# A change to a kernel

A Trainium2 kernel in raw Bass. Each change is traced through the code before it is run; then its result is given, and at the end why.

## The inputs

From the reference program:

~~~python
D_MODEL = 1024
BATCH = 1
SEQ = 256
DEPTH = 2
GRID_W = 64
CTX_LEN = 256
HEAD_DIM = 64
D_CONV = 512
CONV_K = 31
NA_HEADS = 8
NA_MAX_ROWS = 8
NA_COLS = 16
WA_HEADS = 8
WA_KV_HEADS = 2
WA_WINDOW = 128
WA_BLOCK = 128
ROPE_BASE = 10000.0
EPS = 1e-6
D_NA = NA_HEADS * HEAD_DIM
D_WA = WA_HEADS * HEAD_DIM
D_WA_KV = WA_KV_HEADS * HEAD_DIM
SPLIT_SIZES = (2 * D_CONV, D_CONV, D_NA, D_NA, D_NA, D_NA, D_WA, D_WA_KV, D_WA_KV, D_WA, 3 * D_MODEL)
D_IN = sum(SPLIT_SIZES)
SPLIT_POINTS = tuple(int(v) for v in np.cumsum(SPLIT_SIZES)[:-1])
SPLIT_STARTS = (0,) + SPLIT_POINTS
NSA_HEADS = 8
NSA_GROUPS = 2
CMP_BLOCK = 32
CMP_STRIDE = 16
CMP_HIDDEN = 256
SEL_BLOCK = 64
SEL_TOPK = 8
NSA_WINDOW = 512
SWA_HEADS = 8
SWA_GROUPS = 2
SWA_WINDOW = 128
FOX_HEADS = 8
FOX_GATE_BIAS = 3.0
Q_BLOCK = 128
REL_BUCKETS = 32
REL_MAX_DIST = 128
D_FF = 2816
N_BRANCH = 3
LN_EPS = 1e-5
DN_ALPHA = (2 * DEPTH) ** 0.25
DN_BETA = (8 * DEPTH) ** -0.25
W_A = NSA_HEADS * HEAD_DIM
def setup_inputs(seed=0):
    out = dict(first_inputs(seed))
    for name, value in second_inputs(seed + 1).items():
        if name != "x":
            out[name + "_2"] = value
    return out
def setup_inputs(seed=0):
    import zlib
    import numpy as np
    out = dict(_drawn_inputs(seed))
    spreads = {}
    factors = {'ctx': 3.548,
     'norm_g': 8.0,
     'b_ada': 5.718,
     'conv_b': 8.0,
     'cln_g': 8.0,
     'cln_b': 8.0,
     'na_q_norm': 8.0,
     'na_k_norm': 8.0,
     'na_rpb': 8.0,
     'wa_q_norm': 8.0,
     'wa_k_norm': 8.0,
     'wa_sink': 8.0,
     'cmp_pe_k_2': 8.0,
     'cmp_pe_v_2': 7.578,
     'cmp_k_w1_2': 3.358,
     'cmp_k_w2_2': 3.446,
     'swa_sinks_2': 8.0,
     'fox_b_f_2': 64.0,
     'b_gate_2': 64.0}
    for name, (base, spread) in spreads.items():
        noise = np.random.default_rng([zlib.crc32(name.encode()), seed]).standard_normal(out[name].shape)
        drawn = base * np.exp(spread * noise) if base else spread * noise
        out[name] = jnp.asarray(drawn.astype(out[name].dtype))
    for name, factor in factors.items():
        out[name] = (out[name] * factor).astype(out[name].dtype)
    return out
~~~

## The kernel

This version passes the check below. Parts that the changes do not touch are left out, as marked.

~~~python
from contextlib import ExitStack
import numpy as np
import concourse.bass as bass
from concourse import mybir
F32 = mybir.dt.float32
F32R = mybir.dt.float32r
ALU = mybir.AluOpType
ACT = mybir.ActivationFunctionType
AX = mybir.AxisListType
P = 128
D = 1024
KT = D // P
S = 256
DEPTH = 2
DH = 64
# ... lines 16 to 22 left out
CB = 16
HALF = CB * P // 2
RING = 4
NC_CMP = 15
CMP_T = 32
# ... lines 28 to 31 left out
A_VAL, A_GATE_IN, A_GATE, NQ, NK, NV, N_GATE, WQ, WK, WV, W_GATE, MERGE = (
    0, 512, 1024, 1536, 2048, 2560, 3072, 3584, 4096, 4224, 4352, 4864)
QA = 0
KCMP, VCMP, KSLC, VSLC, KWIN, VWIN = (512 + 128 * i for i in range(6))
GA = 1280
QB, KB, VB = 1304, 1816, 1944
# ... lines 38 to 44 stand in the diff
FFN_UP_CHUNKS = FT
FFN_DOWN_CHUNKS = FT // 2
MIX_CHUNKS = 15
CMP_CHUNKS = 4
CHUNKS1 = ADA_CHUNKS + GLU_CHUNKS + QKV_CHUNKS + 3 * (GATE_CHUNKS + MERGE_CHUNKS) + OUT_CHUNKS
# ... lines 50 to 63 left out
RUN = 5 * 31 + GRID_W
# ... lines 65 to 74 left out
        self.sem, self.n = sem, 0
def build(nc, wstream, xT, ctxT, cT, consts, vecs, rpb, rel, out):
    ctx = ExitStack()
    with ctx:
        names = {}
        def sb(name, shape, dt=F32, stack=ctx, side="left"):
            names[name] = names.get(name, 0) + 1
            if names[name] > 1:
                name = f"{name}_{names[name]}"
            return stack.enter_context(nc.sbuf_tensor(name, shape, dt, side=side))
# ... lines 85 to 87 left out
        w_hi = sb("w_hi", [P, 2, CB * P], F32R)
        w_lo = sb("w_lo", [P, 2, CB * P], F32R)
        x = sb("x", [P, KT, 2 * S])
        sb("half_line", [P, HALF_LINE])
        x_hi = sb("x_hi", [P, KT, 2 * S], F32R)
        x_lo = sb("x_lo", [P, KT, 2 * S], F32R)
# ... lines 94 to 98 left out
        def const(name, rows=P):
            a, b = CONSTS[name]
            return cst[0:rows, a:b]
# ... lines 102 to 107 left out
        chunk_done = count("chunk_done")
        acc_free = count("acc_free")
# ... lines 110 to 124 left out
        upper = count("upper")
# ... lines 126 to 131 left out
        cosined = count("cosined")
        finished = count("finished")
        stored = count("stored")
# ... lines 135 to 140 stand in the diff
            c = g0[0] + s + RING
            sp.wait_ge(split_done.sem, 2 * (c - RING + 1) + 4 * i)
            sp.wait_ge(landed[c % 2].sem, 16 * (c // 2 + i))
            sp.dma_start(ring[:, (c + 2 * i) % RING, :], wstream[c + 2 * i]).then_inc(landed[c % 2].sem, 16)
        def round_next(act, i, s):
            c = g0[0] + s + 1
            act.wait_ge(landed[c % 2].sem, 16 * (c // 2 + i + 1))
            if c > 1 or not isinstance(i, int) or i:
                act.wait_ge(chunk_done.sem, c - 1 + 2 * i)
            for half in range(2):
# ... lines 151 to 156 stand in the diff
            for half in range(2):
                rest_half(dve, c, i, half)
# ... lines 159 to 164 stand in the diff
            pairs = n // 2
            if pairs >= 4:
                lead = 0 if g0[0] else 1
# ... lines 168 to 181 left out
        def acc(s, n, at=0):
            a = 2048 * ((g0[0] + s) % 2) + at
            return psum[:, a:a + n]
        def pe_half(pe, i, s, half):
            pe.wait_ge(split_done.sem, 2 * (g0[0] + s) + 1 + half + 4 * i)
        def pe_acc(pe, i, s):
            c = g0[0] + s
            if c > 1 or not isinstance(i, int) or i:
                pe.wait_ge(acc_free.sem, c - 1 + 2 * i)
        def three(pe, o, w_cols, c, hi, lo, first, last):
            pe.matmul(o, w_hi[:, c, w_cols], hi, start=first, stop=False)
            pe.matmul(o, w_hi[:, c, w_cols], lo, start=False, stop=False)
            return pe.matmul(o, w_lo[:, c, w_cols], hi, start=False, stop=last)
        def pe_columns(pe, i, s, hi, lo, tok, kt=KT, before=None):
# ... lines 196 to 206 left out
            mm.then_inc(chunk_done.sem, 1)
        def pe_side_by_side(pe, hi, lo, before, tok=S):
            pe_acc(pe, 0, 0)
            pe_half(pe, 0, 0, 1)
            for k in range(KT):
                before(k)
                for m in range(2):
                    mm = three(pe, acc(0, tok, m * 512), slice((m * KT + k) * P, (m * KT + k + 1) * P), g0[0] % 2,
                               hi(k), lo(k), k == 0, k == KT - 1)
            mm.then_inc(chunk_done.sem, 1)
        def pe_rows(pe, i, s, tok, cols):
            pe_acc(pe, i, s)
            c = (g0[0] + s) % 2
            for t in range(tok // P):
                for k in range(KT):
                    if t == 0 and k % (KT // 2) == 0:
# ... lines 223 to 228 stand in the diff
                    mm = pe.matmul(o, hi, w_lo[:, c, w], start=False, stop=k == KT - 1)
            mm.then_inc(chunk_done.sem, 1)
        def pe_stacked(pe, i, s, o, both, first, last):
            c = (g0[0] + s) % 2
            for k in range(KT):
                if k % (KT // 2) == 0:
                    pe_half(pe, i, s, 2 * k // KT)
# ... lines 236 to 238 left out
            mm.then_inc(chunk_done.sem, 1)
# ... lines 240 to 243 left out
        def start_stage(c_in):
            with nc.Block() as block:
# ... lines 246 to 252 left out
                def _(act):
                    act.dma_start(c_in[:], cT).then_inc(loaded.sem, 16)
                    act.wait_ge(landed[0].sem, 16)
                    for half in range(2):
                        h = slice(half * HALF, (half + 1) * HALF)
                        act.activation(w_hi[:, 0, h], ring[:, 0, h], ACT.Copy).then_inc(hi_done.sem, 1)
# ... lines 259 to 261 left out
                def _(dve):
                    for half in range(2):
                        h = slice(half * HALF, (half + 1) * HALF)
                        dve.wait_ge(hi_done.sem, 1 + half)
                        dve.tensor_tensor(w_lo[:, 0, h], ring[:, 0, h], w_hi[:, 0, h].bitcast(F32),
                                          ALU.subtract).then_inc(split_done.sem, 1)
            step.n, loaded.n = 1, 16
        def mod_stage(mod, rows, layer, scratch, tables):
            b, r0, s0, lb = step.n, rooted.n, scaled_x.n, loaded.n
            b_ada = par(layer, "b_ada")
            with nc.Block() as block:
# ... lines 273 to 287 left out
                def _(act):
                    inverse_root(act, psum[:, 1024:1024 + 2 * S], rs[:], eps_col, r0)
                    if layer == 0:
                        act.wait_ge(read.sem, read.n + 1)
                        act.activation(tables[2][:], psum[0:2 * HEADS, 2048:2048 + 511], ACT.Copy).then_inc(read.sem, 1)
                @block.vector
                def _(dve):
# ... lines 295 to 304 left out
                    dve.tensor_tensor(mod[:], v[:, :, 2:4], mod[:], ALU.add).then_inc(step.sem, 1)
# ... lines 306 to 309 left out
                    dve.wait_ge(rooted.sem, r0 + 2)
                    for k in range(KT):
                        dve.tensor_tensor(scratch(k), x[:, k, :], rs[:], ALU.mult).then_inc(scaled_x.sem, 1)
# ... lines 313 to 396 left out
        def inverse_root(act, mean_square, rs, eps, done):
            act.activation(rs, mean_square, ACT.Ln, bias=eps).then_inc(rooted.sem, 1)
            act.wait_ge(rooted.sem, done + 1)
            act.activation(rs, rs, ACT.Exp, scale=-0.5).then_inc(rooted.sem, 1)
# ... lines 401 to 403 left out
        def model_norm(mod, scales, scratch):
            m0, u0, l0, s0 = mixed.n, upper.n, lower.n, scaled_x.n
# ... lines 406 to 467 left out
        def layer_norm(layer, which):
            gains, biases = par(layer, f"ln{which}_g"), par(layer, f"ln{which}_b")
            r0, s0, u0, l0 = rooted.n, scaled_x.n, upper.n, lower.n
# ... lines 471 to 510 left out
        class Attention:
# ... lines 512 to 585 left out
            def dve(self, dve, t):
# ... lines 587 to 630 left out
                if v in self.ends and self.halves:
                    pair = self.steps[v]["pair"]
                    hi, lo = self.dst(pair)
# ... lines 634 to 653 left out
            def act_exp(self, act, t):
# ... lines 655 to 668 left out
                if self.halves and v in self.ends:
                    pair = self.steps[v]["pair"]
                    hi, _lo = self.dst(pair)
                    act.wait_ge(summed.sem, self.at(summed, v))
                    act.activation(hi, self.out(pair)[:, 0:hi.shape[1]], ACT.Copy).then_inc(taken_hi.sem, 1)
        def attention_buffers(st, keys, turned_at=None, side="left"):
# ... lines 675 to 677 left out
        def merge_stage(layer, branches, y, sg, prod, op_hi, op_lo, tok, take_out, halves):
# ... lines 679 to 685 left out
            u0, l0, m0, a0, w0 = upper.n, lower.n, mixed.n, added.n, gpart.n
# ... lines 687 to 702 left out
            b0, c0, q0, r0, s0, f0 = step.n, centred.n, squared.n, rooted.n, scaled_x.n, affine.n
# ... lines 704 to 866 left out
        eps_col, ln_eps_col = consts_small[:, 0:1], consts_small[:, 1:2]
# ... lines 868 to 878 left out
        def block1(layer):
            tok = 2 * S if layer == 0 else S
            sets = tok // S
            with ExitStack() as st:
                conv_out = sb("conv_out", [P, 4, tok], stack=st)
                nq = sb("nq", [P, 4, tok], stack=st)
                wq = sb("wq", [P, 4, tok], stack=st)
                with ExitStack() as st5:
                    nk = sb("nk", [P, 4, 2 * S], stack=st5, side="right")
                    nv = sb("nv", [P, 4, 512], stack=st5, side="right")
                    def scratch_of_x(k):
                        return (nk, nv)[k // 4][:, k % 4, :]
                    with ExitStack() as st2:
                        rows = sb("rows", [4, 3 * D], stack=st2)
# ... lines 893 to 899 left out
                    wk = sb("wk", [P, 2, 2 * S], stack=st5, side="right")
                    wv = rs[:].rearrange("p (a b) -> p a b", a=4)
# ... lines 902 to 934 left out
        def glu_stage(layer, cpad, glu_gate, tok, norm, na_bias):
# ... lines 936 to 940 left out
            with nc.Block() as block:
# ... lines 942 to 950 left out
                def _(pe):
                    hi, lo = model_operand(tok)
                    for j in range(n):
# ... lines 954 to 957 left out
                        if j < 2:
                            pe.wait_ge(loaded.sem, lb + 32)
                            for h in range(4 * j, 4 * j + 4):
                                if h >= 4:
                                    pe.wait_ge(hpart.sem, p0 + h - 3)
                                rows = bass.AP(na_bias.tensor, na_bias.offset + raw + h * RUN,
# ... lines 964 to 968 left out
                def _(act):
                    norm.act(act)
                    for j in range(n):
                        if j:
                            round_next(act, j // 2, j % 2)
                        act.wait_ge(chunk_done.sem, g0[0] + j + 1)
# ... lines 975 to 1021 left out
        class Conv:
# ... lines 1023 to 1029 left out
            def taps(self, dve, first, end):
                sets = self.tok // S
                for c in range(first, end):
# ... lines 1033 to 1036 left out
                    if k == 0:
                        dve.tensor_scalar(o, src, wc, self.b[:, ct:ct + 1], ALU.mult, ALU.add
                                          ).then_inc(conv_step.sem, 1)
                    else:
                        dve.wait_ge(conv_step.sem, self.c0 + c - 3)
                        dve.scalar_tensor_tensor(out=o, in0=src, scalar=wc, in1=o, op0=ALU.mult, op1=ALU.add
                                                 ).then_inc(conv_step.sem, 1)
        def qkv_stage(layer, tok, conv, nq, nk, nv, wq, wk, wv, tmp, st):
# ... lines 1045 to 1054 stand in the diff
            here = CONV_K * 4 - Conv.LATER
            share = [0] + [t // S for _, t, _ in plan]
# ... lines 1057 to 1071 stand in the diff
                        t = plan[e][1]
                        pe.wait_ge(acc_free.sem, g0[0] + e + 1)
                        if e >= 2:
# ... lines 1075 to 1093 stand in the diff
                            mean_squares(j - 1)
                        if j - 2 in turns:
                            turn(j - 2)
                @block.scalar
                def _(act):
                    for j, (gain, t, o) in enumerate(plan):
# ... lines 1100 to 1109 stand in the diff
                            if j >= 2:
                                act.wait_ge(normed.sem, n0 + j - 1)
                            act.activation(squares_of(j), a, ACT.Square).then_inc(acc_free.sem, 1)
                        e = j - 1
# ... lines 1114 to 1121 stand in the diff
                    for a in (0, 2):
                        dve.tensor_scalar(gains[:, a:a + 1], vec[:, layer, first + a:first + a + 1], DH ** -0.5,
                                          None, ALU.mult).then_inc(read.sem, 1)
                        dve.tensor_copy(gains[:, a + 1:a + 2], vec[:, layer, first + a + 1:first + a + 2]
                                        ).then_inc(read.sem, 1)
                    for j in range(n):
                        rest_next(dve, j // 2, j % 2)
                        if j - 3 in turns:
                            m = turns.index(j - 3)
# ... lines 1131 to 1138 stand in the diff
                def _(pool):
                    def norm(e):
                        pool.wait_ge(gpart.sem, w0 + e + 1)
                        pool.wait_ge(rooted.sem, r0 + 2 * e + 2)
                        o = plan[e][2]
                        pool.tensor_tensor(o, o, squares_of(e), ALU.mult).then_inc(normed.sem, 1)
# ... lines 1145 to 1158 stand in the diff
                    cosine(2)
                    norm(3)
                    finish(2)
                    norm(4)
                    norm(5)
                    cosine(5)
                    norm(6)
                    finish(5)
                    cosine(6)
                    finish(6)
            step.n += normal
            rooted.n += 2 * normal
            gpart.n += normal
            normed.n += normal
# ... lines 1173 to 1178 stand in the diff
        def steps_of(tok, q, k, group, vals, bias, sink, pair0):
            steps = []
            for pair in range(4):
# ... lines 1182 to 1186 left out
                             bias=[bias(a, tile) if tile < 2 else const("zeros") for a in h],
# ... lines 1188 to 1224 left out
        class RelBias:
# ... lines 1226 to 1246 left out
            def dve(self, dve, part):
                dve.wait_ge(parted.sem, self.f0 + part + 1)
                for k in (range(6), range(6, 8))[part]:
                    dve.tensor_tensor(rel_bias[:, 2 * k:2 * k + 2, :], self.bank(k).rearrange("p (h k) -> p h k", h=2),
                                      const("causal" if k < 4 else "causal_band").unsqueeze(1).to_broadcast(
                                          [P, 2, 256]), ALU.add).then_inc(mixed.sem, 1)
# ... lines 1253 to 1260 left out
        def ffn_stage(layer, norm, more=True, bias=None):
# ... lines 1262 to 1266 left out
            d0, v0 = tile_done.n, updated.n
            def tile_ready(n):
                return (updated.sem, v0 + n + 1) if n < KT - 1 else (acc_free.sem, g0[0] + up + down)
            r0, h0, l0, x0 = read.n, upper.n, lower.n, affine.n
            with ExitStack() as st:
# ... lines 1272 to 1286 left out
                with nc.Block() as block:
# ... lines 1288 to 1293 left out
                    def _(pe):
                        hi, lo = (lambda k: x_hi[:, k, at:at + S]), (lambda k: x_lo[:, k, at:at + S])
# ... lines 1296 to 1337 left out
                    def _(act):
                        if norm:
                            norm.act(act)
                        def chunk(i, s):
                            if not (norm and first(i, s)):
                                round_next(act, i, s)
                            act.wait_ge(chunk_done.sem, g0[0] + s + 1 + 2 * i)
                            act.wait_ge(acc_free.sem, g0[0] + s - 1 + 2 * i)
                            act.activation(gate[:, s, :], acc(s, S), ACT.Silu).then_inc(read.sem, 1)
# ... lines 1347 to 1353 left out
                    def _(dve):
                        if norm:
                            norm.dve(dve)
                        def chunk(i, s):
                            if not (norm and first(i, s)):
                                rest_next(dve, i, s)
                            dve.wait_ge(read.sem, r0 + s + 1 + 2 * i)
# ... lines 1361 to 1371 left out
                        for n, m in enumerate(order):
                            if n < KT - 1:
                                dve.wait_ge(tile_done.sem, d0 + n + 1)
                            else:
                                dve.wait_ge(chunk_done.sem, g0[0] + up + down)
# ... lines 1377 to 1384 left out
                    def _(pool):
                        def chunk(i, s):
                            j = 2 * i + s
                            pool.wait_ge(acc_free.sem, g0[0] + s + 1 + 2 * i)
                            pool.tensor_copy(h_hi[:, j, :], hid[:, s, :]).then_inc(upper.sem, 1)
                            pool.wait_ge(upper.sem, h0 + s + 1 + 2 * i)
                            pool.tensor_tensor(h_lo[:, j, :], hid[:, s, :], h_hi[:, j, :].bitcast(F32),
                                               ALU.subtract).then_inc(lower.sem, 1)
# ... lines 1393 to 1399 left out
        def mix_stage(layer):
            with ExitStack() as st:
# ... lines 1402 to 1404 left out
                qb = (x_hi[:, 4:8, S:], x_lo[:, 4:8, S:])
                qa = [sb("qa", [P, 4, S], F32R, stack=st) for _ in range(2)]
                v_b = sb("v_b", [P, 2, 160], stack=st, side="right")
                def queries(qs):
                    return [("kk", tuple(t[:, m:m + 2, :] for t in qs), DH ** -0.5) for m in (0, 2)]
                def in_place_of(qs):
                    return lambda p: tuple(t[:, p, :] for t in qs)
                with ExitStack() as st2:
# ... lines 1413 to 1418 left out
                    with ExitStack() as st3:
                        project_and_compress(layer, [("kv", kv_cmp, 1.0), ("kd", tuple(a[:] for a in kk_sw), 1.0),
                                                     *queries(qa), ("r", v_sw[:], 1.0), ("r", v_b[:], 1.0)],
                                             layer_norm(layer, 1), kkc, vc, v_b, gates, st3)
                    qc = [sb("qc", [P, 4, S], F32R, stack=st, side="right") for _ in range(2)]
                    kkb = [sb("kkb", [P, 2, S], F32R, stack=st, side="right") for _ in range(2)]
                    fox_bias = [sb("fox_bias", [P, HEADS, P * (qt + 1)], stack=st, side="right") for qt in range(2)]
                    forget = Forget(layer, v_b, fox_bias, st)
                    bufs = attention_buffers(st, S, side="right")
# ... lines 1428 to 1434 stand in the diff
                with ExitStack() as st2:
                    y = sb("y", [P, KT, S], stack=st2)
                    sg = sb("sg", [P, 4, S], stack=st2)
                    others = Attention(other_steps(layer, (qb, qc), kkb, kkf, v_b, v_c, fox_bias),
                                       lambda pair: in_place_of((qb, qc)[pair // 4])(pair % 4), bufs,
                                       turn_bank=3072, outs=(2560, 3584), halves=True)
                    attend_and_merge(others, (qa, qb, qc), y, sg, prod, par(layer, "half_b_gate"),
                                     Moments(list(range(KT)), 1024))
        def woven(steps, halves, extra=()):
            out, done = [], 0
# ... lines 1445 to 1451 left out
        def pe_half_columns(pe, j, half, hi, lo, kt, place, middle, before=None):
# ... lines 1453 to 1464 left out
        def pe_half_rows(pe, j, t, cols, middle):
# ... lines 1466 to 1470 left out
            for k in range(KT):
# ... lines 1472 to 1474 left out
                hi, lo = x_hi[:, k, t * P:t * P + P], x_lo[:, k, t * P:t * P + P]
# ... lines 1476 to 1510 left out
        def round_ahead(act, j, half):
            c = g0[0] + j + 1
            if half == 0:
                act.wait_ge(landed[c % 2].sem, 16 * (c // 2 + 1))
                act.wait_ge(chunk_done.sem, c - 1)
# ... lines 1516 to 1530 stand in the diff
                    split = SplitSteps(pe, a)
                    for what, j, half in items:
                        if what == "step":
# ... lines 1534 to 1546 stand in the diff
                    def take(j):
                        kind, o, scale = plan[j]
                        act.wait_ge(chunk_done.sem, g0[0] + j + 1)
# ... lines 1550 to 1555 stand in the diff
                        if j and half == 0:
                            take(j - 1)
                        round_ahead(act, j, half)
# ... lines 1559 to 1561 left out
                def _(dve):
                    def take(j):
                        kind, o, scale = plan[j]
                        if kind == "kk":
# ... lines 1566 to 1571 stand in the diff
                        elif what == "extra":
                            forget.dve(dve, j)
                        else:
                            rest_behind(dve, j, half)
                            if j and half == 1:
                                take(j - 1)
# ... lines 1578 to 1583 stand in the diff
            for b in range(3):
                for h in range(2):
                    seq += [("merge", b, 2 * h), ("merge", b, 2 * h + 1), ("proj", b, h)]
# ... lines 1587 to 1589 left out
            u0, l0, a0, p0 = upper.n, lower.n, added.n, parted.n
# ... lines 1591 to 1600 left out
            with nc.Block() as block:
# ... lines 1602 to 1605 left out
                def _(pe):
                    hi, lo = model_operand(S)
                    split = SplitSteps(pe, a)
                    for what, j, half in items:
# ... lines 1610 to 1621 left out
                        elif kind == "out":
                            def y_made(k):
                                if k in (0, 4, 6) and i == 0:
                                    pe.wait_ge(lower.sem, l0 + (0, 4, 6).index(k) + 1)
# ... lines 1626 to 1629 left out
                        if half:
                            mm.then_inc(chunk_done.sem, 1)
# ... lines 1632 to 1635 left out
                def _(act):
                    def y_upper(m):
                        act.activation(x_hi[:, m, 0:S], y[:, m, :], ACT.Copy, scale=0.5).then_inc(upper.sem, 1)
                    def take(j):
                        kind, b, i = seq[j]
                        if kind == "merge":
                            act.wait_ge(chunk_done.sem, g0[0] + j + 1)
# ... lines 1643 to 1653 left out
                    def half_chunk(j, half):
# ... lines 1655 to 1657 left out
                        if (j, half) == (last_proj, 1):
                            act.wait_ge(chunk_done.sem, g0[0] + j)
# ... lines 1660 to 1664 left out
                def _(dve):
                    def y_lower(part, m):
                        dve.wait_ge(upper.sem, u0 + part + 1)
# ... lines 1668 to 1670 left out
                    def take(j):
                        kind, b, i = seq[j]
                        if kind == "out":
                            xs = x[:, 2 * i:2 * i + 2, 0:S]
                            dve.wait_ge(chunk_done.sem, g0[0] + j + 1)
                            dve.scalar_tensor_tensor(out=xs, in0=xs, scalar=DN_ALPHA,
                                                     in1=acc(j, 2 * S).rearrange("p (m t) -> p m t", m=2),
                                                     op0=ALU.mult, op1=ALU.add).then_inc(acc_free.sem, 1)
# ... lines 1679 to 1728 left out
        def project_and_compress(layer, plan, norm, kkc, vc, v_b, gates, st):
            flat = sb("flat", [P, 4, CMP_T // 2, NC_CMP], stack=st)
            sb("half_line", [P, HALF_LINE], stack=st)
            both = sb("both", [P, 2, CMP_T // 2, P], F32R, stack=st)
            rows = sb("rows", [DH, 2, 256], stack=st)
# ... lines 1734 to 1737 left out
            low, high = slice(0, DH), slice(DH, P)
            u0, rb, hb, lb, b, gb = upper.n, read.n, hpart.n, lpart.n, step.n, gpart.n
            c0, d0, s0 = copied.n, doubled.n, stored.n
            halves = [j for j, (kind, _, _) in enumerate(plan) if kind in ("kd", "kk")]
# ... lines 1742 to 1898 left out
        class Forget:
# ... lines 1900 to 1911 left out
            def dve(self, dve, part):
# ... lines 1913 to 1931 left out
                if part > 4 and part % 2:
                    for h in range(part - 5, part - 3):
                        dve.wait_ge(read.sem, self.rb + part - 3)
                        for qt in range(2):
                            nk = P * (qt + 1)
# ... lines 1937 to 1948 left out
            def pe(self, pe, part):
# ... lines 1950 to 1959 left out
                if part >= 4 and part % 2 == 0:
                    if part == 4:
                        pe.wait_ge(step.sem, self.b + 9)
                    else:
                        pe.wait_ge(mixed.sem, self.m0 + 2 * (part - 4))
# ... lines 1965 to 2018 left out
        with nc.Block() as block:
            @block.vector
            def _(dve):
                dve.wait_ge(rooted.sem, rooted.n)
                for k in range(KT):
                    dve.scalar_tensor_tensor(out=x[:, k, 0:S], in0=x[:, k, 0:S], scalar=gains[:, k:k + 1],
                                             in1=rs[:, 0:S], op0=ALU.mult, op1=ALU.mult).then_inc(scaled_x.sem, 1)
# ... lines 2026 to 2037 left out
def _cols(w, cols):
    kt = w.shape[0] // P
    return w[:, cols].reshape(kt, P, -1, P).transpose(1, 2, 0, 3).reshape(P, -1)
def _rows(w, cols):
    a = np.zeros((w.shape[0], 256), w.dtype)
    a[:, :len(cols)] = w[:, cols]
# ... lines 2044 to 2051 stand in the diff
    n = 0
    def put(a):
        nonlocal n
        out[n] = a
        n += 1
    def span(w, a, m):
        for c in range(a, a + m, 256):
            put(_cols(w, _r(c, 256)))
    def merge(w_gate, at, w_proj):
        for h in range(2):
            span(w_gate, at + 512 * h, 512)
            put(_cols(w_proj, _r(512 * h, 512)))
    for l in range(DEPTH):
        w = v["w_in"][l]
        for c in range(0, 3 * D, 256):
# ... lines 2067 to 2078 stand in the diff
        span(v["w_o"][l], 0, D)
    for l in range(DEPTH):
        def ffn(name):
            w1, w2 = v[name + "_w1_2"][l], v[name + "_w2_2"][l]
            for t in range(FT):
                put(_cols(w1, np.concatenate([_r(t * P, P), _r(D_FF + t * P, P)])))
# ... lines 2085 to 2088 left out
        for pair in ((KCMP, VCMP), (KSLC, KWIN)):
            put(_cols(w, np.concatenate([_r(c, 128) for c in pair])))
        span(w, QA, 512)
        put(_rows(w, np.concatenate([_r(VSLC, 128), _r(VWIN, 128)])))
        put(_rows(w, np.concatenate([_r(VB, 128), _r(GA, 24), _r(FC, 8)])))
        for name in ("cmp_k_w1_2", "cmp_v_w1_2"):
# ... lines 2095 to 2101 stand in the diff
            put(_rows(w, _r(VC + c, 256)))
        for b, proj in enumerate(("w_br_a_2", "w_br_b_2", "w_br_c_2")):
            merge(v["w_gate_2"][l], D * b, v[proj][l])
        span(v["w_out_2"][l], 0, D)
# ... lines 2106 to 2110 left out
    def put(l, name, a):
        s, e = VECS[name]
        out[:, l, s:e] = a
# ... lines 2114 to 2136 left out
def constants():
    out = np.zeros((P, N_CONST), np.float32)
    def put(name, a):
        s, e = CONSTS[name]
        out[:a.shape[0], s:e] = a
# ... lines 2142 to 2161 left out
    put("band", np.concatenate([np.where(abs(128 * q + p[:, None] - k[None]) <= 128, 0.0, -BIG) for q in range(2)],
                               axis=1))
# ... lines 2164 to 2167 left out
    put("cmp_mask", np.concatenate([np.where(ends[None] <= 128 * q + p[:, None], 0.0, -BIG) for q in range(2)],
                                   axis=1))
# ... lines 2170 to 2181 left out
def kernel(**inputs):
# ... lines 2183 to 2185 left out
    def tiles(a):
# ... lines 2187 to 2203 left out
~~~

## The check

Each version is built for the chip and then run in the instruction-level simulator with its race detector on. The run must end, and the outputs must be finite and agree with the reference within bounds. A version can fail by a data race, a semaphore race, a deadlock, NaN or inf, wrong values, a read of memory that it has not written, or a refusal by the build. The simulator fills memory that was never written with NaN and refuses most reads of bytes that still belong to an earlier tile.

## Change 1, to the kernel above

~~~diff
--- before.py
+++ after.py
@@ -38,7 +38,7 @@
 QC, KC, VC, FC = 2072, 2584, 3096, 3608
 ADA_CHUNKS = 12
 GLU_CHUNKS = 4
-QKV_CHUNKS = 10
+QKV_CHUNKS = 9
 GATE_CHUNKS = 2
 MERGE_CHUNKS = 6
 OUT_CHUNKS = 4
@@ -135,6 +135,7 @@
         copied = count("copied")
         doubled = count("doubled")
         g0 = [0]
+        half_empty = set()
         def load_ahead(sp, n):
             each_chunk(sp, min(n, CHUNKS + 1 - RING - g0[0]), lambda i, s: load_one(sp, i, s))
         def load_one(sp, i, s):
@@ -151,6 +152,8 @@
                 round_half(act, c, i, half)
         def round_half(act, c, i, half):
             h = slice(half * HALF, (half + 1) * HALF)
+            if isinstance(i, int) and half and c + 2 * i in half_empty:
+                h = slice(HALF, HALF + 8)
             act.activation(w_hi[:, c % 2, h], ring[:, (c + 2 * i) % RING, h], ACT.Copy).then_inc(hi_done.sem, 1)
         def rest_next(dve, i, s):
             c = g0[0] + s + 1
@@ -159,6 +162,8 @@
         def rest_half(dve, c, i, half):
             h = slice(half * HALF, (half + 1) * HALF)
             dve.wait_ge(hi_done.sem, 2 * c + 1 + half + 4 * i)
+            if isinstance(i, int) and half and c + 2 * i in half_empty:
+                h = slice(HALF, HALF + 8)
             dve.tensor_tensor(w_lo[:, c % 2, h], ring[:, (c + 2 * i) % RING, h],
                               w_hi[:, c % 2, h].bitcast(F32), ALU.subtract).then_inc(split_done.sem, 1)
         def each_chunk(eng, n, body):
@@ -223,6 +228,22 @@
                         pe_half(pe, i, s, 2 * k // KT)
                     o = acc(s, cols, t * 256)
                     w = slice(k * 256, k * 256 + cols)
+                    hi, lo = x_hi[:, k, t * P:t * P + P], x_lo[:, k, t * P:t * P + P]
+                    pe.matmul(o, hi, w_hi[:, c, w], start=k == 0, stop=False)
+                    pe.matmul(o, lo, w_hi[:, c, w], start=False, stop=False)
+                    mm = pe.matmul(o, hi, w_lo[:, c, w], start=False, stop=k == KT - 1)
+            mm.then_inc(chunk_done.sem, 1)
+        def pe_keys_and_values(pe, i, s):
+            pe_acc(pe, i, s)
+            c = (g0[0] + s) % 2
+            pe_half(pe, i, s, 0)
+            for k in range(KT):
+                three(pe, acc(s, 2 * S), slice(k * P, k * P + P), c, x_hi[:, k, :], x_lo[:, k, :], k == 0, k == KT - 1)
+            pe_half(pe, i, s, 1)
+            for t in range(2 * S // P):
+                o = acc(s, P, 512 + t * P)
+                for k in range(KT):
+                    w = slice(HALF + k * P, HALF + k * P + P)
                     hi, lo = x_hi[:, k, t * P:t * P + P], x_lo[:, k, t * P:t * P + P]
                     pe.matmul(o, hi, w_hi[:, c, w], start=k == 0, stop=False)
                     pe.matmul(o, lo, w_hi[:, c, w], start=False, stop=False)
@@ -1045,10 +1066,13 @@
             sets = tok // S
             gains = sb("gains", [P, 4], stack=st)
             sines = sb("sines", [P, 2, S], stack=st)
-            plan = [(1, 2 * S, nk[:, 0:2, :]), (1, 2 * S, nk[:, 2:4, :]), (3, 2 * S, wk[:, :, :]),
+            wk_once = sb("wk_once", [P, 1, 2 * S], stack=st)
+            plan = [(1, 2 * S, nk[:, 0:2, :]), (1, 2 * S, nk[:, 2:4, :]), (3, 2 * S, wk_once[:]),
                     (0, tok, nq[:, 0:2, 0:tok]), (0, tok, nq[:, 2:4, 0:tok]),
                     (2, tok, wq[:, 0:2, 0:tok]), (2, tok, wq[:, 2:4, 0:tok]),
-                    (None, 2 * S, nv[:, :, 0:256]), (None, 2 * S, nv[:, :, 256:512]), (None, 2 * S, wv)]
+                    (None, 2 * S, nv[:, :, 0:256]), (None, 2 * S, nv[:, :, 256:512])]
+            tiles = [o.shape[1] for _, _, o in plan]
+            KEYS = 2
             n = QKV_CHUNKS
             normal = 7
             turns = (2, 5, 6)
@@ -1057,15 +1081,23 @@
             cuts = [round(here * sum(share[:j + 1]) / sum(share)) for j in range(n + 1)]
             b, r0, w0, n0, t0, s0, f0, c0, d0 = (c.n for c in (
                 step, rooted, gpart, normed, rotated, sined, cosined, finished, read))
+            b0 = doubled.n
             def spare(e, k):
                 a = 2048 * ((g0[0] + e) % 2) + 1024
                 return psum[:, a:a + k]
             def squares_of(e):
-                return tmp[:, 2 * (e % 2):2 * (e % 2) + 2, 0:plan[e][1]]
+                return tmp[:, 2 * (e % 2):2 * (e % 2) + tiles[e], 0:plan[e][1]]
             with nc.Block() as block:
                 @block.sync
                 def _(sp):
-                    load_ahead(sp, n)
+                    for j in range(n):
+                        load_one(sp, j // 2, j % 2)
+                        if j == 5:
+                            sp.wait_ge(finished.sem, c0 + 1)
+                            for g, once in enumerate((slice(0, DH), slice(DH, P))):
+                                for both in (slice(0, DH), slice(DH, P)):
+                                    sp.dma_start(wk[both, g, :], wk_once[once, 0, :]).then_inc(doubled.sem, 16)
+                    sp.wait_ge(doubled.sem, b0 + 64)
                 @block.tensor
                 def _(pe):
                     def mean_squares(e):
@@ -1075,19 +1107,21 @@
                             pe.wait_ge(rooted.sem, r0 + 2 * (e - 2) + 1)
                             if e - 2 in turns:
                                 pe.wait_ge(sined.sem, s0 + turns.index(e - 2) + 1)
-                        for m in range(2):
+                        for m in range(tiles[e]):
                             mm = pe.matmul(spare(e, 1024)[:, m * t:m * t + t], const("head_mean"),
                                            squares_of(e)[:, m, :], start=True, stop=True)
                         mm.then_inc(step.sem, 1)
                     def turn(e):
                         pe.wait_ge(normed.sem, n0 + e + 1)
-                        for m in range(2):
+                        for m in range(tiles[e]):
                             mm = pe.matmul(spare(e, 512)[:, m * S:m * S + S], const("rotate"),
                                            plan[e][2][:, m, 0:S], start=True, stop=True)
                         mm.then_inc(rotated.sem, 1)
                     for j, (gain, t, o) in enumerate(plan):
                         if gain is None:
-                            pe_rows(pe, j // 2, j % 2, t, min(256, o.shape[2]))
+                            pe_rows(pe, j // 2, j % 2, t, 256)
+                        elif j == KEYS:
+                            pe_keys_and_values(pe, j // 2, j % 2)
                         else:
                             pe_columns(pe, j // 2, j % 2, *model_operand(t), t)
                         if 0 <= j - 1 < normal:
@@ -1100,10 +1134,12 @@
                         round_next(act, j // 2, j % 2)
                         act.wait_ge(chunk_done.sem, g0[0] + j + 1)
                         if gain is None:
-                            a = acc(j % 2, 1024).rearrange("p (t c) -> p t c", t=4)[:, :, 0:o.shape[2]]
+                            a = acc(j % 2, 1024).rearrange("p (t c) -> p t c", t=4)
                             act.activation(o, a, ACT.Copy).then_inc(acc_free.sem, 1)
                         else:
-                            a = acc(j % 2, 2 * t).rearrange("p (m t) -> p m t", m=2)
+                            a = acc(j % 2, tiles[j] * t).rearrange("p (m t) -> p m t", m=tiles[j])
+                            if j == KEYS:
+                                act.activation(wv, acc(j % 2, 512, 512).rearrange("p (t c) -> p t c", t=4), ACT.Copy)
                             act.wait_ge(read.sem, d0 + 4)
                             act.activation(o, a, ACT.Identity, scale=gains[:, gain:gain + 1]
                                            ).then_inc(gpart.sem, 1)
@@ -1114,8 +1150,8 @@
                         if 0 <= e < normal:
                             act.wait_ge(step.sem, b + e + 1)
                             t = plan[e][1]
-                            inverse_root(act, spare(e, 2 * t).rearrange("p (m t) -> p m t", m=2), squares_of(e),
-                                         eps_col, r0 + 2 * e)
+                            inverse_root(act, spare(e, tiles[e] * t).rearrange("p (m t) -> p m t", m=tiles[e]),
+                                         squares_of(e), eps_col, r0 + 2 * e)
                 @block.vector
                 def _(dve):
                     first = VECS["na_q"][0]
@@ -1131,8 +1167,9 @@
                             dve.wait_ge(rotated.sem, t0 + m + 1)
                             if m:
                                 dve.wait_ge(finished.sem, c0 + m)
-                            dve.tensor_tensor(sines[:], spare(j - 3, 2 * S).rearrange("p (m t) -> p m t", m=2),
-                                              const("sin").unsqueeze(1).to_broadcast([P, 2, S]), ALU.mult
+                            k = tiles[j - 3]
+                            dve.tensor_tensor(sines[:, 0:k], spare(j - 3, k * S).rearrange("p (m t) -> p m t", m=k),
+                                              const("sin").unsqueeze(1).to_broadcast([P, k, S]), ALU.mult
                                               ).then_inc(sined.sem, 1)
                         conv.taps(dve, cuts[j], cuts[j + 1])
                 @block.gpsimd
@@ -1145,14 +1182,14 @@
                     def cosine(e):
                         pool.wait_ge(rotated.sem, t0 + turns.index(e) + 1)
                         q = plan[e][2][:, :, 0:S]
-                        pool.tensor_tensor(q, q, const("cos").unsqueeze(1).to_broadcast([P, 2, S]), ALU.mult
+                        pool.tensor_tensor(q, q, const("cos").unsqueeze(1).to_broadcast([P, tiles[e], S]), ALU.mult
                                            ).then_inc(cosined.sem, 1)
                     def finish(e):
                         m = turns.index(e) + 1
                         pool.wait_ge(cosined.sem, f0 + m)
                         pool.wait_ge(sined.sem, s0 + m)
                         q = plan[e][2][:, :, 0:S]
-                        pool.tensor_tensor(q, q, sines[:], ALU.add).then_inc(finished.sem, 1)
+                        pool.tensor_tensor(q, q, sines[:, 0:tiles[e]], ALU.add).then_inc(finished.sem, 1)
                     norm(0)
                     norm(1)
                     norm(2)
@@ -1173,6 +1210,7 @@
             for c in (rotated, sined, cosined, finished):
                 c.n += len(turns)
             read.n += 4
+            doubled.n += 64
             used(n)
         def before_zeros(t, at, zeros):
             return bass.AP(t.tensor, t.offset + at, [list(t.ap[0]), [zeros - at, 2], [1, 256]])
@@ -1428,7 +1466,7 @@
                     near = Attention(nsa_steps(qa, kkc, kks, kkw, v_sw, vc, gates), in_place_of(qa), bufs,
                                      turn_bank=3072, outs=(512, 2560), halves=True)
                     attend_and_project(near, forget, [
-                        *queries(qb), ("kk", (kkb[0][:], kkb[1][:]), 1.0), *queries(qc),
+                        *queries(qb), ("kd", (kkb[0][:], kkb[1][:]), 1.0), *queries(qc),
                         ("kk", (kkf[0][:, 0:2, :], kkf[1][:, 0:2, :]), 1.0),
                         ("kk", (kkf[0][:, 2:4, :], kkf[1][:, 2:4, :]), 1.0),
                         ("r", v_c[:, 0:4:2, :], 1.0), ("r", v_c[:, 1:4:2, :], 1.0)])
@@ -1516,15 +1554,28 @@
             round_half(act, c, 0, half)
         def attend_and_project(a, forget, plan):
             n = len(plan)
-            u0 = upper.n
-            halves = [j for j, (kind, _, _) in enumerate(plan) if kind == "kk"]
+            u0, c0, d0 = upper.n, copied.n, doubled.n
+            halves = [j for j, (kind, _, _) in enumerate(plan) if kind in ("kk", "kd")]
+            KEYS = 2
+            half_empty.add(g0[0] + KEYS)
+            low, high = slice(0, DH), slice(DH, P)
             items = woven(a.length, 2 * n, [(e, 2 * e + 1) for e in range(forget.PARTS)])
             def result(j):
                 return acc(j, 512).rearrange("p (m t) -> p m t", m=2)
             with nc.Block() as block:
                 @block.sync
                 def _(sp):
-                    load_ahead(sp, n)
+                    for j in range(n):
+                        load_one(sp, j // 2, j % 2)
+                        if j == KEYS + 2:
+                            sp.wait_ge(upper.sem, u0 + halves.index(KEYS) + 1)
+                            sp.wait_ge(copied.sem, c0 + 2)
+                            sp.wait_ge(acc_free.sem, g0[0] + KEYS + 1)
+                            for part in plan[KEYS][1]:
+                                t = part.bitcast(F32)
+                                sp.dma_start(t[high, 0, :], t[low, 0, :]).then_inc(doubled.sem, 16)
+                                sp.dma_start(t[low, 1, :], t[high, 1, :]).then_inc(doubled.sem, 16)
+                    sp.wait_ge(doubled.sem, d0 + 64)
                 @block.tensor
                 def _(pe):
                     hi, lo = model_operand(S)
@@ -1534,13 +1585,13 @@
                             split.step(j)
                         elif what == "extra":
                             forget.pe(pe, j)
-                        else:
+                        elif (j, half) != (KEYS, 1):
                             kind, o, _ = plan[j]
                             if kind == "r":
                                 mm = pe_half_rows(pe, j, half, o.shape[2], split.rest)
                             else:
                                 mm = pe_half_columns(pe, j, half, hi, lo, KT, lambda m: acc(j, S, S * m), split.rest)
-                            if half:
+                            if half or j == KEYS:
                                 mm.then_inc(chunk_done.sem, 1)
                 @block.scalar
                 def _(act):
@@ -1550,6 +1601,9 @@
                         act.wait_ge(acc_free.sem, g0[0] + j)
                         if kind == "r":
                             act.activation(o, result(j)[:, :, 0:o.shape[2]], ACT.Copy).then_inc(acc_free.sem, 1)
+                        elif kind == "kd":
+                            for g, (r, done) in enumerate(((low, copied), (high, upper))):
+                                act.activation(o[0][r, g, :], acc(j, S)[r], ACT.Copy).then_inc(done.sem, 1)
                         else:
                             act.activation(o[0], result(j), ACT.Copy, scale=scale).then_inc(upper.sem, 1)
                     def half_chunk(j, half):
@@ -1566,6 +1620,12 @@
                             dve.wait_ge(upper.sem, u0 + halves.index(j) + 1)
                             dve.scalar_tensor_tensor(out=o[1], in0=result(j), scalar=scale, in1=o[0].bitcast(F32),
                                                      op0=ALU.mult, op1=ALU.subtract).then_inc(acc_free.sem, 1)
+                        elif kind == "kd":
+                            dve.wait_ge(upper.sem, u0 + halves.index(j) + 1)
+                            dve.wait_ge(copied.sem, c0 + 1)
+                            for g, (r, done) in enumerate(((low, copied), (high, acc_free))):
+                                dve.tensor_tensor(o[1][r, g, :], acc(j, S)[r], o[0][r, g, :].bitcast(F32),
+                                                  ALU.subtract).then_inc(done.sem, 1)
                     for what, j, half in items:
                         if what == "step":
                             a.dve(dve, j)
@@ -1578,6 +1638,8 @@
                     rest_behind(dve, n, 0)
                     take(n - 1)
             upper.n += len(halves)
+            copied.n += 2
+            doubled.n += 64
             used(n)
         def attend_and_merge(a, branches, y, sg, prod, bias, moments):
             seq = []
@@ -2044,8 +2106,10 @@
     return a.reshape(-1, P, 256).transpose(1, 0, 2).reshape(P, -1)
 def _r(a, n):
     return np.arange(a, a + n)
-def _twice(a):
-    return np.concatenate([_r(a, DH), _r(a, DH), _r(a + DH, DH), _r(a + DH, DH)])
+def _cols_and_rows(w, cols, rows):
+    a = np.zeros((w.shape[0], 128), w.dtype)
+    a[:, :len(rows)] = w[:, rows]
+    return np.concatenate([_cols(w, cols), a.reshape(-1, P, 128).transpose(1, 0, 2).reshape(P, -1)], axis=1)
 def weight_stream(v):
     out = np.empty((CHUNKS + 1, P, CB * P), np.float32)
     out[CHUNKS] = 0.0
@@ -2067,12 +2131,11 @@
             put(_rows(v["w_ada"][l], _r(c, 256)))
         span(w, A_VAL, 1024)
         span(w, NK, 512)
-        put(_cols(w, _twice(WK)))
+        put(_cols_and_rows(w, _r(WK, 128), _r(WV, 128)))
         span(w, NQ, 512)
         span(w, WQ, 512)
         for c in (0, 256):
             put(_rows(w, _r(NV + c, 256)))
-        put(_rows(w, _r(WV, 128)))
         for b, (gate, proj) in zip((1, 2, 0), ((N_GATE, "w_proj_b"), (W_GATE, "w_proj_c"), (A_GATE, "w_proj_a"))):
             span(w, gate, 512)
             merge(w, MERGE + D * b, v[proj][l])
@@ -2095,7 +2158,7 @@
             for t in range(2):
                 put(_rows(v[name][l][t * D:(t + 1) * D], _r(0, 256)))
         span(w, QB, 512)
-        put(_cols(w, _twice(KB)))
+        put(_cols_and_rows(w, _r(KB, 128), _r(0, 0)))
         span(w, QC, 512)
         span(w, KC, 512)
         for c in (0, 256):
~~~

### Trace

1. Hunks in order.
- `QKV_CHUNKS` goes from 10 to 9, so `n` and the later values of `g0` change.
- `half_empty` makes `round_half` and `rest_half` touch 8 columns of the second half for a marked chunk.
- `pe_keys_and_values` is new. It writes keys at `acc(s, 2*S)` and values at offset 512 of the same accumulator.
- The qkv plan loses its `wv` entry and gains `wk_once` and `tiles`. `squares_of`, the means, the turns, the sines and the cosines take `tiles[e]`.
- The qkv SP loop issues four copies from `wk_once` to `wk` on `doubled`.
- The qkv scalar engine copies `wv` at `j == KEYS`.
- `attend_and_project` gets kind `"kd"` with `copied`, `doubled`, four copies and a skipped PE half.
- `_twice` becomes `_cols_and_rows`, and one `put` goes from the stream.

2. Weight layout. `_cols` on 128 columns gives k*128 for k = 0..7, which is 1024 = `HALF` columns. The rows part adds 8*128 more, for 2048 = `CB * P`. `pe_keys_and_values` reads `k*P` and `HALF + k*P`, which matches. `_r(0, 0)` selects nothing, so the second half for `KB` stays zero. The stream order keys, NQ, WQ, NV matches the plan, which has 9 entries.

3. PSUM for chunk `KEYS`. Keys fill one bank (512 fp32). The four value groups of 128 columns fill the next one. Each group runs k = 0..7 before the next `start`, and the Trainium skill's PSUM page says that such a start clears bits and not data. Finished groups therefore survive. `spare` begins at offset 1024, in other banks.

4. Is the `wv` copy, which carries no increment, ordered before PE reuses its bank? It precedes the Identity and Square activations on ScalarE, and Square raises `acc_free`. The Identity read of the same accumulator already raises only `gpart`, while `pe_acc` waits on `acc_free`. The skill's PSUM page calls the ScalarE queue strict FIFO, and an increment attached to an engine instruction fires at its completion. Shapes agree: `wv` is [128, 4, 128], and 512 columns split in four. No fault is established here.

5. The `wk` copies. SP at j = 5 waits for `finished` at c0+1. That is `finish(2)`, which follows `cosine(2)`, which follows `rotated`, which follows `normed` n0+3. Both token halves of `wk_once` are then final. The only wait on the four copies is for the full b0+64. Does this SP stall starve the ring? Loads through chunk g0+9 are already issued at that point, and `finish(2)` needs the DVE trip j = 5, whose `rest_next` needs only chunk g0+6. It progresses.

6. Space: `wk_once` adds 2 KiB per partition. The total cannot be formed from the printed lines.

7. The plan is now one chunk shorter, so what lagged behind the chunks? PE at trip j runs `mean_squares(j - 1)` and, if `j - 2 in turns`, `turn(j - 2)`. With turns (2, 5, 6) these fall at j = 4, 7 and 8. All lie inside the 9 plan entries, so `rotated` reaches t0+3. ScalarE uses `e = j - 1`, and e = 6 falls at j = 7, which is inside.

8. VectorE has the longest lag: `for j in range(n): rest_next(...)`, then `if j - 3 in turns`, then the multiply that increments `sined`. By hand with n = 9:
- j = 0: j-3 = -3, nothing.
- j = 5: j-3 = 2, m = 0, `sined` reaches s0+1.
- j = 8: j-3 = 5, m = 1, it waits `rotated` t0+2 and `finished` c0+1, and `sined` reaches s0+2.
- j = 9 would give j-3 = 6, m = 2. `range(9)` has no j = 9.

With n = 10 this trip existed and made the third increment.

9. Does some tail make the sines of turn 6? The hunk prints `conv.taps(dve, cuts[j], cuts[j + 1])` and directly after it `@block.gpsimd`, so nothing follows the loop. The only `.then_inc(sined.sem, 1)` in this stage is in the loop. `cuts` has 10 entries and `cuts[9]` equals `here`, so the conv taps are complete; only the sine work is lost.

10. The consumer: Pool ends with `cosine(6)` and `finish(6)`. In `finish`, `m = turns.index(6) + 1 = 3`, so it executes `pool.wait_ge(sined.sem, s0 + 3)`. The value stops at s0+2. In layer 0 every engine but Pool can finish its own part of this block, and Pool waits for ever. Increments from a later block cannot help: Pool must leave this wait before reaching later instructions, and the next `sined` work is layer 1's qkv stage, whose sines need `rotated` and Pool's `normed`.

11. Does an earlier fault come first? At layer 0 qkv, g0 = 16, which is even as before. Earlier stages keep their code, since `half_empty` is empty there. PE's `mean_squares(6)` waits through `e - 2 = 4`, not in turns, so nothing earlier blocks. Before the stuck wait, `finish(5)` needs `sined` s0+2, which arrives at j = 8.

12. The rest, briefly. In `attend_and_project`, the low writes raise `copied` to c0+1 and then c0+2, and the high writes raise `upper` and `acc_free`. SP waits for `upper`, `copied` c0+2 and `acc_free` g0+3, which covers all four source pieces. PE skips item (2, 1) and raises `chunk_done` at (2, 0). `SplitSteps` is left out. After layer 0's qkv, `g0` is odd in the first block's later stages up to layer 1's qkv; the printed accumulator addresses follow its parity, and the left-out lines cannot be judged.

13. Weighing: the new data paths trace cleanly where printed. The missing third sine step is certain on every schedule and sits in the first qkv stage, ahead of any doubt about later parity. The forecast is a hang: Pool waits on `sined` for s0+3 while VectorE's loop ends at s0+2.

Verdict before the run: it deadlocks (chance of passing: 3 in 100).

### Result

The version deadlocked.

~~~text
DeadlockException: Deadlock detected!
simulate(): machine quiescent with 6 timeline(s) still parked — deadlock:
  Core 0: PL waits for DVE, DVE waits for PL.
  The program has branches, so an instruction said to be still to come may never run.
  Core 0: PL is stuck at I-2086 (TensorTensor, kernel.py:1192): sined (Sem127) is 2 and must be >= 3. DVE I-7231 (TensorTensor, kernel.py:1171) would add 1, but comes 612 instructions after I-2097, where DVE is stuck; 1 more instruction would add to it.
  Core 0: DVE is stuck at I-2097 (EventSemaphore, just before kernel.py:623): barrier_Pool_Activation_PE_DVE_SP_release (Sem97) is 0 and must be >= 1. PL I-2102 (EventSemaphore) would add 4, but comes 4 instructions after I-2086, where PL is stuck; 20 more instructions would add to it.
  Core 0: PE is stuck at I-2095 (EventSemaphore, just before kernel.py:580): barrier_Pool_Activation_PE_DVE_SP_release (Sem97) is 0 and must be >= 1. PL I-2102 (EventSemaphore) would add 4, but comes 4 instructions after I-2086, where PL is stuck; 20 more instructions would add to it.
  Core 0: SP is stuck at I-2099 (EventSemaphore, just after kernel.py:145): barrier_Pool_Activation_PE_DVE_SP_release (Sem97) is 0 and must be >= 1. PL I-2102 (EventSemaphore) would add 4, but comes 4 instructions after I-2086, where PL is stuck; 20 more instructions would add to it.
  ... the rest is left out
~~~

## Trying a fix

Steps 8 to 10 found this fault. The message has Pool stuck in `finish(6)` with `sined` at 2 and 3 required, while VectorE is already past its loop at the block barrier. The repair must supply trip j = 9's sines without a tenth chunk or more taps.

~~~diff
--- before.py
+++ after.py
@@ -1161,6 +1161,7 @@
                         dve.tensor_copy(gains[:, a + 1:a + 2], vec[:, layer, first + a + 1:first + a + 2]
                                         ).then_inc(read.sem, 1)
-                    for j in range(n):
-                        rest_next(dve, j // 2, j % 2)
+                    for j in range(n + 1):
+                        if j < n:
+                            rest_next(dve, j // 2, j % 2)
                         if j - 3 in turns:
                             m = turns.index(j - 3)
@@ -1172,5 +1173,6 @@
                                               const("sin").unsqueeze(1).to_broadcast([P, k, S]), ALU.mult
                                               ).then_inc(sined.sem, 1)
-                        conv.taps(dve, cuts[j], cuts[j + 1])
+                        if j < n:
+                            conv.taps(dve, cuts[j], cuts[j + 1])
                 @block.gpsimd
                 def _(pool):
~~~

Trip j = 9 now only waits for `rotated` t0+3 and `finished` c0+2, writes the sines of turn 6 and raises `sined` to s0+3. Neither wait depends on `finish(6)`, and no chunk is left to overwrite that spare bank. The guards keep the split and tap counts. The main risk is hidden: odd `g0` through left-out stages, and the skipped PE half beside `SplitSteps`. A pass is more likely than not. Chance of passing: 72 in 100.

The patched version passed the check.

The run confirms that the tenth trip supplies the missing sines, and that nothing behind it fails the check; the patched version was not run on a chip. The patch cures the fault and keeps the whole change. The last sines now follow all of this stage's conv taps. The two guards ran together, so neither is proven alone.

## Why change 1 failed

The rule comes from the code: a wait for more than the increments that can reach it never ends. Before the change, the `wv` entry gave the plan a tenth chunk, and its trip also served `j - 3 = 6`; nothing tied the loop's end to `turns`. A chip would hang too (not run); the skill's debugging page names unsatisfiable semaphore waits as a cause of hangs.

The trace in hindsight. The forecast was right, for the right cause. Step 8 decided it by running `j - 3` to the last trip and finding no j = 9; step 10 paired that with the wait for s0+3. The first run settles that the build accepts the space left open in step 6. The patched version keeps the `wv` copy without an increment, `pe_keys_and_values` and the `"kd"` path, so the doubts of steps 4 and 12 drew no objection in the simulator. It also ran those later stages with an odd `g0`, which step 12 could not judge, as it could not judge `SplitSteps`.

To carry over. When a change shortens a loop whose body also does work for an item several trips back, run every lagged condition (here `j - 3 in turns`) to the new last trip and compare its increments with the highest value a consumer waits for.
